# A change to a kernel

A Trainium2 kernel in Tile. Each change is traced through the code before it is run; then its result is given, and at the end why.

## The inputs

From the reference program:

~~~python
D_MODEL = 1024
BATCH = 1
SEQ = 1024
DEPTH = 2
DEC_BATCH = 8
DEC_SEQ = 1
PAST_LEN = 2048
PAGE_SIZE = 128
HEAD_DIM = 64
SELF_WIDTH = 3 * D_MODEL // 4
N_HEADS_FOX = SELF_WIDTH // HEAD_DIM
N_HEADS_DIFF = SELF_WIDTH // (2 * HEAD_DIM)
N_MEM = 256
N_HEADS_MEM = 4
MEM_WIDTH = D_MODEL - SELF_WIDTH
MEM_HEAD_DIM = MEM_WIDTH // N_HEADS_MEM
D_FF = -(-8 * D_MODEL // (3 * 256)) * 256
ROPE_THETA = 10000.0
Q_BLOCK = 128
NORM_EPS = 1e-6
NEG_INF = -1e30
N_FOX = (DEPTH + 1) // 2
N_DIFF = DEPTH // 2
FOX_IN = 3 * SELF_WIDTH + N_HEADS_FOX + MEM_WIDTH
DIFF_IN = 3 * SELF_WIDTH + MEM_WIDTH
POOL_NUM, POOL_DEN = 5, 4
FORGET_BIAS_INIT = 2.0
kernel_name = 'fox_diff_memory_hybrid_step'
~~~

The reference program's inputs, by name, type and shape:

~~~text
x_prompt: float32 [1, 1024, 1024]
x_sample: float32 [8, 1, 1024]
cache_fox_k: float32 [1, 160, 128, 12, 64]
cache_fox_v: float32 [1, 160, 128, 12, 64]
cache_fox_logf: float32 [1, 160, 128, 12]
cache_diff_k: float32 [1, 160, 128, 6, 128]
cache_diff_v: float32 [1, 160, 128, 6, 128]
cache_mem_k: float32 [2, 8, 256, 4, 64]
cache_mem_v: float32 [2, 8, 256, 4, 64]
page_table: int32 [8, 16]
mem_prompt: float32 [1, 256, 1024]
w_in_fox: float32 [1, 1024, 2572]
b_f_fox: float32 [1, 12]
w_in_diff: float32 [1, 1024, 2560]
lam_q1: float32 [1, 64]
lam_k1: float32 [1, 64]
lam_q2: float32 [1, 64]
lam_k2: float32 [1, 64]
g_subln: float32 [1, 128]
g_pre_mix: float32 [2, 1024]
g_post_mix: float32 [2, 1024]
g_pre_ffn: float32 [2, 1024]
g_post_ffn: float32 [2, 1024]
g_mem: float32 [2, 1024]
w_mem_kv: float32 [2, 1024, 512]
w_out: float32 [2, 1024, 1024]
w_gate_up: float32 [2, 1024, 5632]
w_down: float32 [2, 2816, 1024]
~~~

## The kernel

This version passes the check below. Parts that the changes do not touch are left out, as marked.

~~~python
import math
from collections import deque
from contextlib import ExitStack, nullcontext
import concourse.bass as bass
import concourse.tile as tile
from concourse import mybir
from concourse._compat import with_exitstack
F32 = mybir.dt.float32
F32R = mybir.dt.float32r
I32 = mybir.dt.int32
AF = mybir.ActivationFunctionType
ALU = mybir.AluOpType
# ... lines 13 to 15 left out
SW = 768
# ... lines 17 to 36 left out
THIRDS = ((0, 3, 384), (3, 3, 384), (6, 2, 264))
class Tags:
    def __init__(self, pool, bufs, alias=None):
        self.pool, self.bufs, self.alias = pool, bufs, alias or {}
    def tile(self, shape, dt, name=None, tag=None):
        tag = self.alias.get(tag, tag)
        return self.pool.tile(shape, dt, name=name, tag=tag, bufs=self.bufs.get(tag, 2))
# ... lines 44 to 46 left out
class Pinned:
    def __init__(self, tc):
        self.tc, self.eng, self.last, self.now = tc, tc.nc.tensor, None, 0.0
    def pin(self, ins, columns):
        if self.last is not None:
            self.tc.add_manual_dep(
                ins.ins, self.last,
                mybir.DependencyInfo(mybir.DependencyClass.NoSync, mybir.DependencyReason.DATA), reason="order",
            )
        self.last = ins.ins.name
        self.now += columns / 2400
    def matmul(self, out, w, x, **k):
        n = math.prod(x.shape[1:])
        self.pin(self.eng.matmul(out, w, x, **k), max(n, 256) if x.dtype == F32R else 2 * max(2 * n, 256))
# ... lines 61 to 65 left out
class Step:
    def __init__(self, tc, io, ctx):
# ... lines 68 to 76 left out
        cp = self.const = ctx.enter_context(tc.tile_pool(name="const", bufs=1))
        self.xpool = ctx.enter_context(tc.tile_pool(name="xpool", bufs=1))
        self.wpool = ctx.enter_context(tc.tile_pool(name="wpool", bufs=1))
        self.dec = Tags(
            ctx.enter_context(tc.tile_pool(name="dec", bufs=1)),
# ... lines 82 to 87 left out
        self.pt = cp.tile([1, 128], I32, name="pt")
# ... lines 89 to 96 left out
    def load_constants(self):
# ... lines 98 to 102 left out
        nc.sync.dma_start(self.pt, table.rearrange("(o n) -> o n", o=1))
# ... lines 104 to 110 left out
    def bank(self, tag, name, n=512):
        return self.ps.tile([128, n], F32, name=name, tag=tag, bufs=self.banks[tag])
    def phase(self, cx, name, banks):
        self.banks = banks
        self.ps = cx.enter_context(self.tc.tile_pool(name=name, bufs=1, space=PSUM, reuse_waits="tile"))
# ... lines 116 to 121 left out
    def d3(self, name, n=768):
        return self.dec.tile([128, 792], F32, name=name, tag="d3")[:, :n]
    def hi(self, out, src):
        self.nc.scalar.activation(out, src, AF.Copy)
    def lo(self, out, src, hi, eng=None):
        (eng or self.nc.vector).tensor_tensor(out, src, hi.bitcast(F32), op=ALU.subtract)
    def wunit(self, wp, src, n, name, pairs=False, step=4):
# ... lines 129 to 131 left out
        for i in range(8 // step):
            pool = wp.pools[i % len(wp.pools)]
            raw = pool.tile([128, step, n], F32, name=f"r_{name}{i}", tag="wraw")
            self.last_w = nc.sync.dma_start(raw, src[:, step * i : step * i + step, :]).ins
            h = pool.tile([128, step, n], F32R, name=f"h_{name}{i}", tag="whi")
# ... lines 137 to 145 left out
    def wcols(self, wp, w, c0, n, name, pairs=False, step=4):
        return self.wunit(wp, w[:, c0 : c0 + n].rearrange("(k p) c -> p k c", p=128), n, name, pairs, step)
# ... lines 148 to 177 left out
    def later(self, make):
        got = []
        def part():
            if not got:
                got.append(make())
            return got[0]
        return Part([lambda: part().makers[0]()], [lambda: part().ticks[0]()])
# ... lines 185 to 238 left out
    def cols(self, x, c0, n):
        return lambda k, j: x[:, k, j, c0 : c0 + n]
# ... lines 241 to 246 left out
        t = pool.tile([128, cols], F32, name=name, tag="st")
# ... lines 248 to 253 left out
    def sumsq(self, pool, src, r, junk, name):
        ss = pool.tile([128, 1], F32, name=name, tag="st")
        self.nc.scalar.activation(junk[:r], src, AF.Square, accum_out=ss[:r])
        return ss
    def norm(self, pool, h, r, g, xn, name, junk=None):
        ss = self.sumsq(pool, h[:r], r, xn if junk is None else junk, f"ss_{name}")
        rs = self.rstd(pool, ss[:r], r, D, f"rs_{name}")
        self.nc.vector.scalar_tensor_tensor(xn[:r], h[:r], rs[:r], g[:r], op0=ALU.mult, op1=ALU.mult)
    def to_x(self, xn, r, x, c0, name):
        for k0 in (0, 4):
            tv = self.b1(f"xt_{name}{k0}").rearrange("p (k t) -> p k t", t=128)
            for k in range(4):
                self.pe.transpose(tv[:, k, :r], xn[:r, (k0 + k) * 128 : (k0 + k + 1) * 128], self.ident[:r, :r])
            for c, o in x(tv, k0):
                self.hi(o[:, :, 0, c0 : c0 + r], c[:, :, :r])
                self.lo(o[:, :, 1, c0 : c0 + r], c[:, :, :r], o[:, :, 0, c0 : c0 + r])
    def rows(self, ti):
        return 128 if ti < 8 else 8
    def xtile(self, t, name):
        n = THIRDS[t][2]
        return self.xpool.tile([128, 8, 2, n], F32R, name=name, tag="x" + "ABC"[t])
    def load_h(self, pool, ti, src, name):
        h = pool.tile([128, D], F32, name=name, tag="nat")
        r = self.rows(ti)
        self.nc.sync.dma_start(h[:r], src(ti))
        return h
    def finish_tile(self, pool, acc, o, ti, hsrc, hdst, g_post, g_pre, x, name, wait, row=None):
        nc = self.nc
        r = self.rows(ti)
        h = self.load_h(pool, ti, hsrc, f"h_{name}")
        y = pool.tile([128, D], F32, name=f"yn_{name}", tag="nat")
        if row is None:
            yp = self.b2(f"y_{name}")
            for k in range(8):
                self.pe.transpose(yp[:r, k * 128 : (k + 1) * 128], acc(k)[:, o : o + r], self.ident)
            ss = self.sumsq(pool, yp[:r], r, y, f"sy_{name}")
            self.hi(y[:r], yp[:r])
            row = y
        else:
            ss = self.sumsq(pool, row[:r], r, y, f"sy_{name}")
        rs = self.rstd(pool, ss[:r], r, D, f"ry_{name}")
        nc.vector.scalar_tensor_tensor(y[:r], row[:r], rs[:r], g_post[:r], op0=ALU.mult, op1=ALU.mult)
        nc.vector.tensor_tensor(h[:r], h[:r], y[:r], op=ALU.add)
        nc.sync.dma_start(hdst(ti), h[:r])
        if x is not None:
            self.norm(pool, h, r, g_pre, y, name)
            yield wait
            self.to_x(y, r, lambda tv, k0: [(tv, x[:, k0 : k0 + 4])], o, name)
    def q_split(self, src, n, c0, qq, ql):
        nc = self.nc
        part = lambda a, e, c: a[64 * e : 64 * e + 64, c : c + n]
        for e in range(2):
            same = part(qq[e], e, c0)
            nc.scalar.activation(same, part(src, e, 0), AF.Copy, scale=0.125)
# ... lines 308 to 314 stand in the diff
        part = lambda a, e, c: a[64 * e : 64 * e + 64, c : c + n]
        for e in range(2):
            self.hi(part(kk[e], e, c0), part(src, e, 0))
        for e in range(2):
            self.lo(part(kk[e], 1 - e, c0), part(f, e, 0), part(kk[e], e, c0))
    def to_nat(self, src, nt, name):
        tp = self.b1(name).rearrange("p (k t) -> p k t", t=128)
# ... lines 322 to 335 stand in the diff
        return ap[:, :w] if w <= 512 else ap[:, :w].rearrange("p (a b) -> p a b", a=2)
    def peaks(self, pool, s, last, bias, name):
        nc = self.nc
        nm = pool.tile([128, 1], F32, name=f"nm_{name}", tag="sm")
        if last is not None:
            nc.vector.tensor_tensor(last, last, self.mask, op=ALU.add)
        self.last_v = nc.vector.tensor_tensor_reduce(
            out=s, in0=s, in1=bias, scale=-1.0, scalar=3e38, op0=ALU.add, op1=ALU.min, accum_out=nm
        ).ins.name
        return nm
    def causal(self, zm, w):
        if w <= 512:
            return zm[:, 640 - w :]
        h = w // 2
        return bass.AP(tensor=zm.tensor, offset=zm.offset, ap=[list(zm.ap[0]), [640 - h, 2], [1, h]])
    def weights(self, pool, s, nm, w, l, name):
        n = 512 if w <= 512 else 1024
        p = pool.tile([128, n], F32, name=f"p_{name}", tag="pS" if n == 512 else "p")
        self.nc.scalar.activation(
            self.two(p, w), s, AF.Exp, bias=nm, scale=-1.0, accum_out=l
        )
        return p
    def to_keys(self, pool, tp, n, name):
        t = pool.tile([128, 512], F32, name=f"pt_{name}", tag="pt")
        self.n_t += 1
        if self.n_t % self.vshare == 0:
            self.nc.vector.tensor_copy(t[:, :n], tp[:, :n])
        else:
            self.nc.scalar.activation(t[:, :n], tp[:, :n], AF.Copy)
        return t
    def mem_part(self, pool, qq, ql, kk, vs, e, blocks, t0, dst, name):
        nc = self.nc
        name = f"{name}{e}{blocks[0]}"
        nb = len(blocks)
        got = {}
        sm = lambda n: pool.tile([128, 2], F32, name=f"{n}_{name}", tag="sm")
        def make():
# ... lines 373 to 383 stand in the diff
            p = got["p"] = pool.tile([128, 512], F32, name=f"p_{name}", tag="pS")
            for i in range(nb):
                nc.scalar.activation(
                    p[:, i * 256 : i * 256 + 256], s[:, i], AF.Exp, bias=nm[:, i : i + 1], accum_out=l[:, i : i + 1]
                )
            nc.vector.reciprocal(rl[:, :nb], l[:, :nb])
            got["r"] = rl
        def tick():
            tp = self.b1(f"tp_{name}")
            for i in range(2 * nb):
                self.pe.transpose(tp[:, i * 128 : i * 128 + 128], got["p"][:, i * 128 : i * 128 + 128], self.ident)
            pt = self.to_keys(pool, tp, 256 * nb, name)
            def use():
                for i, b in enumerate(blocks):
                    av = self.b1(f"av_{name}{i}")[:, :64]
                    for kb in range(2):
                        c = (2 * i + kb) * 128
                        self.pe.matmul(av, pt[:, c : c + 128], vs(kb, e), start=kb == 0, stop=kb == 1)
                    o = pool.tile([128, 64], F32, name=f"ao_{name}{i}", tag="ao")
                    nc.scalar.activation(o, av, AF.Copy, scale=got["r"][:, i : i + 1])
                    nc.sync.dma_start(dst(b), o)
            return use
        return Part([make], [tick])
    def self_part(self, pool, qq, ql, kk, vs, subs, qb, bias, width, done, name):
        nc = self.nc
        w = (qb + 1) * 128
        es, merge = subs
        name = f"{name}{es[0]}{qb}"
        pe, got = {}, {}
        l = pool.tile([128, 2], F32, name=f"l_{name}", tag="sm")
# ... lines 414 to 420 stand in the diff
            if merge is None:
                nc.vector.reciprocal(r[:, :1], l[:, :1])
                got["p"] = pe[0]
                return
            yield
            if i == 1:
                got["p"] = pe[0]
                f = pool.tile([128, 1], F32, name=f"f_{name}", tag="sm")
                nc.vector.reciprocal(r, l)
                nc.vector.tensor_scalar(f, r[:, 1:2], l[:, 0:1], merge, op0=ALU.mult, op1=ALU.mult)
                nc.vector.scalar_tensor_tensor(pe[0][:, :w], pe[1][:, :w], f, pe[0][:, :w], op0=ALU.mult, op1=ALU.add)
        def tick(k4):
            nk = min(4, qb + 1 - k4)
            tp = self.b1(f"tp_{name}{k4}")
            for i in range(nk):
                self.pe.transpose(
                    tp[:, i * 128 : i * 128 + 128], got["p"][:, (k4 + i) * 128 : (k4 + i + 1) * 128], self.ident
                )
            pt = self.to_keys(pool, tp, nk * 128, f"{name}{k4}")
            def use():
                if k4 == 0:
                    got["av"] = self.b1(f"av_{name}")[:, :width]
                av = got["av"]
                for i in range(nk):
                    kb = k4 + i
                    self.pe.matmul(av, pt[:, i * 128 : i * 128 + 128], vs(kb), start=kb == 0, stop=kb == qb)
                if k4 + nk > qb:
                    done(av, r[:, :1], name)
            return use
        return Part(
            [lambda i=i, e=e: make(i, e) for i, e in enumerate(es)], [lambda k=k: tick(k) for k in range(0, qb + 1, 4)]
        )
    def decode(self, l, st):
        nc, dec, io = self.nc, self.dec, self.io
        kc, vc = (io["cache_fox_k"], io["cache_fox_v"]) if l == 0 else (io["cache_diff_k"], io["cache_diff_v"])
        kc = kc.rearrange("o n t h d -> (o n) t (h d)")
        vc = vc.rearrange("o n t h d -> (o n) t (h d)")
        t3 = lambda n: self.d3(f"{n}_{l}")
        sm = lambda n, c=1: dec.tile([128, c], F32, name=f"{n}_{l}", tag=f"ds{c}")
        s = st["s"]
        s4 = s.rearrange("p (b h g) -> p b h g", b=8, g=16)
        def page(src, b, g, name):
            if st.get("sums") and len(asked) % 3 == 2:
                t = st["sums"].tile([128, 768], F32, name=f"{name}_{l}", tag="pg")
            else:
                t = t3(name)
            with ExitStack() as cx:
                for ins in (asked[-3:-2] or []) + ([self.last_w] if self.last_w else []):
                    cx.enter_context(self.tc.issue_after(ins))
                rv = nc.sync.value_load(self.pt[0:1, b * 16 + g : b * 16 + g + 1], min_val=0, max_val=159)
            asked.append(nc.sync.dma_start(t, src[bass.ds(rv, 1)].rearrange("o t d -> (o t) d")).ins)
            return t
        asked = self.asked
        for b in range(8):
            q = t3(f"qb{b}")
            nc.sync.dma_start(q, st["qscr"][b : b + 1, :].broadcast_to([128, 768]))
            if l == 0:
                sb = sm("sb", 192).rearrange("p (h g) -> p h g", g=16)
# ... lines 479 to 496 left out
        snew = sm("snew")
        nc.vector.tensor_reduce(snew[:96], q96, axis=AX, op=ALU.add)
        if l == 0:
            lf96 = sm("lf96")
# ... lines 501 to 503 left out
        rl = sm("rl")
# ... lines 505 to 509 left out
        else:
            nh = 6
            c = sm("c")
# ... lines 513 to 523 left out
            pn = sm("pn")
# ... lines 525 to 537 left out
        def total(b, acc):
            tp = self.b2(f"act{b}_{l}")
            for hp in range(6):
                self.pe.transpose(
                    tp[:, hp * 128 : hp * 128 + 128], acc[:, hp * 128 : hp * 128 + 128], self.ident
# ... lines 543 to 576 left out
        tmp = sm("tmp", 48)
# ... lines 578 to 592 left out
    def decode_memory(self, l, st):
        nc, dec, io = self.nc, self.dec, self.io
        t3 = lambda n: self.d3(f"{n}_{l}")
        sm = lambda n, c=1: dec.tile([128, c], F32, name=f"{n}_{l}", tag=f"ds{c}")
        smT = st["smT"]
        mk, mv = io["cache_mem_k"][l], io["cache_mem_v"][l]
        smem = sm("smem", 64)
# ... lines 600 to 611 left out
        rl = sm("rlm")
# ... lines 613 to 621 left out
        def gather(b, v):
            op = self.b1(f"opm{b}_{l}")
            for hp in range(2):
                self.pe.matmul(
                    op[:, hp : hp + 1], v[:, 0, hp * 128 : hp * 128 + 128], self.ones[:, :1], start=True, stop=True
# ... lines 627 to 646 left out
    def fox_bias(self, s, pool):
        nc, io = self.nc, self.io
        G = pool.tile([128, 1536], F32, name="G", tag="G")
        with self.tc.issue_after(self.last_w):
            nc.gpsimd.indirect_dma_start(
                out=G, out_offset=None, in_=io["cache_fox_logf"].rearrange("o n t h -> (o n) (t h)"),
                in_offset=bass.IndirectOffsetOnAxis(ap=self.ptc[:, 0:1], axis=0),
            )
        Gv = G.rearrange("p (t h) -> p h t", h=12)
        tt = pool.tile([128, 12], F32, name="tt", tag="tt")
        nc.vector.tensor_reduce(tt, Gv, axis=AX, op=ALU.add)
        s4 = s.rearrange("p (b h g) -> p b h g", b=8, g=16)
        yield 20.0
        for h0 in range(0, 12, 4):
# ... lines 661 to 663 left out
            lt = pool.tile([128, 512], F32, name=f"lt{h0}", tag="pS")
            wm = pool.tile([128, 512], F32, name=f"wm{h0}", tag="pS")
            nc.scalar.activation(lt, tp.rearrange("p h t -> p (h t)"), AF.Copy)
            for h in range(4):
                nc.vector.tensor_scalar(
                    wm[:, h * 128 : h * 128 + 128], self.m2, tt[:, h0 + h : h0 + h + 1], None, op0=ALU.mult
# ... lines 670 to 678 left out
    def small_softmax(self, dec, s, s3, nc_, snew, name):
        nc = self.nc
        sm = lambda n: dec.tile([128, 1], F32, name=f"{n}_{name}", tag="ds1")
# ... lines 682 to 687 left out
        m = sm("m")
# ... lines 689 to 704 left out
        lsum, pnew = sm("ls"), None
        if snew is None:
            nc.vector.tensor_copy(lsum[:nc_], lp[:nc_, :1])
        else:
            pnew = sm("pnew")
            d = sm("dn")
# ... lines 711 to 714 left out
    def memory_norm(self, l, pool, st):
        nc, io = self.nc, self.io
        tg = Tags(pool.pool, pool.bufs, {"nat": "p", "gb": "u4"})
        g = self.gbcast(tg, io["g_mem"][l : l + 1], f"gm{l}")
        x = st["mx"] = [pool.tile([128, 2, 2, 256], F32R, name=f"xm{l}{i}", tag="u4") for i in range(4)]
        for ti in range(2):
# ... lines 721 to 726 left out
            self.to_x(xn, 128, lambda tv, k0: [(tv[:, 2 * i : 2 * i + 2], x[k0 // 2 + i]) for i in range(2)], ti * 128, f"m{l}{ti}")
    def memory_kv(self, l, wp, pool, st):
# ... lines 729 to 731 left out
        def natural(c, f):
            tp = self.to_nat(f, 2, f"mn{l}{c}")
            cs = slice((c % 2) * 128, (c % 2) * 128 + 128)
# ... lines 735 to 739 left out
        def block(c):
            x = st["mx"]
            if c == 0:
                kk = pool.tile([128, 4, 256], F32R, name=f"mkk{l}", tag="u4")
                st["mkk"] = [kk[:, h] for h in range(4)]
                st["mv"] = pool.tile([128, 2, 256], F32, name=f"mv{l}", tag="u4")
# ... lines 746 to 748 left out
            f = pool.tile([128, 384], F32, name=f"mf{l}{c}", tag="kvf")[:, :256]
# ... lines 750 to 755 left out
    def fox_gates(self, w_in, wp, pool, xs, st):
# ... lines 757 to 790 left out
        def block(t):
# ... lines 792 to 796 left out
            tl = lambda nm, c, tag: pool.tile([128, c], F32, name=f"{nm}{t}", tag=tag)[:12, :n]
            z, e, u = tl("fz", 384, "kvf"), tl("fe", 512, "pS"), tl("fu", 512, "pt")
# ... lines 799 to 808 left out
            nc.vector.tensor_tensor(u, u, d, op=ALU.mult)
            nc.vector.tensor_tensor(u, u, e, op=ALU.mult)
            nc.vector.scalar_tensor_tensor(z, z, 0.0, u, op0=ALU.min, op1=ALU.subtract)
            self.spawn(after(t, t0, nt, z), 18.0)
            self.beat()
        return [lambda t=t: block(t) for t in range(3)]
    def rope(self, pool, ps, n, t, st, name):
        nc = self.nc
        f = pool.tile([128, 384], F32, name=f"rf_{name}", tag="kvf")
        sw = pool.tile([128, 384], F32, name=f"rs_{name}", tag="rsw")
        c0 = THIRDS[t][0] * 128
        nc.vector.stream_shuffle(sw[:, :n], ps[:, :n], [i ^ 1 for i in range(32)])
        nc.vector.tensor_tensor(f[:, :n], ps[:, :n], st["cos"][:, c0 : c0 + n], op=ALU.mult)
        nc.gpsimd.tensor_tensor(sw[:, :n], sw[:, :n], st["sin"][:, c0 : c0 + n], op=ALU.mult)
        nc.vector.tensor_tensor(f[:, :n], f[:, :n], sw[:, :n], op=ALU.add)
        return f
    def sample_q(self, l, w_in, wp, xs, st):
        nc = self.nc
        got = []
        def block(u):
            if not got:
                got.append(self.d3(f"qs{l}")[:8])
            q = got[0]
            w = self.wcols(wp, w_in, u * 256, 256, f"qs{l}{u}", step=2)
            qp = self.bg(f"qs{l}{u}")
            for k in range(8):
                wh, wl = w(k)
                for i, (a, j) in enumerate(((wh, 0), (wh, 1), (wl, 0))):
                    self.pe.matmul(
                        qp[:8, :256], xs[2][:, k, j, 256:264], a, start=(k == 0 and i == 0), stop=(k == 7 and i == 2)
                    )
            nc.vector.tensor_scalar(q[:, u * 256 : u * 256 + 256], qp[:8, :256], 0.125, None, op0=ALU.mult)
            if u == 2:
                rows(q)
        def rows(q):
            if l == 1:
                t = [self.d3(f"qt{l}{i}")[:8] for i in range(2)]
                c = st["rs"].unsqueeze(1)
                v = lambda a, i: a.rearrange("p (h e d) -> p h e d", e=2, d=32)[:, :, i, :]
                cos, sin = (c[:, :, i * 32 : i * 32 + 32].to_broadcast([8, 12, 32]) for i in range(2))
                nc.vector.tensor_tensor(v(t[0], 0), v(q, 0), cos, op=ALU.mult)
                nc.vector.tensor_tensor(v(t[0], 1), v(q, 1), cos, op=ALU.mult)
                nc.vector.tensor_tensor(v(t[1], 0), v(q, 1), sin, op=ALU.mult)
                nc.vector.tensor_tensor(v(t[1], 1), v(q, 0), sin, op=ALU.mult)
                nc.vector.tensor_tensor(v(q, 0), v(t[0], 0), v(t[1], 0), op=ALU.subtract)
                nc.vector.tensor_tensor(v(q, 1), v(t[0], 1), v(t[1], 1), op=ALU.add)
            nc.sync.dma_start(st["qscr"], q)
        return [lambda u=u: block(u) for u in range(3)]
    def mixer(self, l, xs, st, begin):
        nc, io, tc = self.nc, self.io, self.tc
        w_in = io["w_in_fox"][0] if l == 0 else io["w_in_diff"][0]
        self.lag, self.ahead, self.vshare = LAG[l], AHEAD[l], VSHARE[l]
# ... lines 861 to 872 stand in the diff
            ks = lambda t: THIRDS[t][2] if t < 2 else 256
            rs = [{} for _ in range(6)]
            def weights(hp, a, t):
                return self.wcols(wp, w_in, a * SW + hp * 128, 128, f"w{l}{hp}{a}{t}", l == 1 and a < 2)
            def early():
                rs[0]["w"] = weights(0, 0, 0)
            ready = begin(Tags(main.pool, main.bufs, {"nat": "u4", "gb": "u4"}), early)
            def qkt(nm):
                return [main.tile([128, 1024], F32R, name=f"{nm}{l}{e}", tag="u4") for e in range(2)]
            ok, ov = (io["fox_k_prompt"], io["fox_v_prompt"]) if l == 0 else (io["diff_k_prompt"], io["diff_v_prompt"])
            oks, ovs = (io["fox_k_sample"], io["fox_v_sample"]) if l == 0 else (io["diff_k_sample"], io["diff_v_sample"])
            ok, ov = (a[0, 0].rearrange("(t p) h d -> p t (h d)", p=128) for a in (ok, ov))
            oks, ovs = (a[0, :, 0].rearrange("b h d -> b (h d)") for a in (oks, ovs))
            def mem_project(c, thirds, made):
                w = self.wcols(wp, w_in, off + c * 128, 128, f"qm{l}{c}{thirds[0]}")
                for t in thirds:
# ... lines 889 to 898 stand in the diff
                    made[c, t] = qq, ql
                    if t == 2:
                        qs = main.tile([128, 8], F32, name=f"qms{l}{c}", tag="s8")
                        nc.vector.tensor_scalar(qs, ps[:, 256:264], 0.125, None, op0=ALU.mult)
                        self.spawn(sample_rows(qs, nm, [st["qmscr"][:, c * 128 : c * 128 + 128]]), 3.0)
                    self.beat()
            def sample_rows(src, nm, dsts, pairs=False):
                tq = self.b1(f"ts{nm}")
                self.pe.transpose(tq[:8, :128], src, self.ident)
                sn = main.tile([8, 128], F32, name=f"sn{nm}", tag="n8")
                if pairs:
                    nc.vector.tensor_copy(self.paired(sn), self.paired(tq[:8, :128], True))
                else:
                    nc.vector.tensor_copy(sn, tq[:8, :128])
                for d in dsts:
                    nc.sync.dma_start(d, sn)
                return
                yield
            def mem_parts(c, t, made):
                vs = lambda kb, e: st["mv"][:, kb, (2 * c + e) * 64 : (2 * c + e) * 64 + 64]
                t0, nt, _ = THIRDS[t]
                def part(e, blocks):
                    c0 = SW + c * 128 + e * 64
                    return self.mem_part(
                        main, *made[c, t], st["mkk"][2 * c : 2 * c + 2], vs, e, blocks, t0,
                        lambda i: st["mN"][i][:, c0 : c0 + 64], f"m{l}{c}",
                    )
                groups = [tuple(range(t0 + i, t0 + min(i + 2, nt))) for i in range(0, nt, 2)]
                return [self.later(lambda e=e, g=g: part(e, g)) for g in groups for e in range(2)]
            def natural(a, t, hp, f, r):
                t0, nt, _ = THIRDS[t]
                nm = f"{l}{hp}{a}{t}"
                cs = slice(hp * 128, hp * 128 + 128)
                tp = self.to_nat(f, nt, f"tn{nm}")
                nat = r["v"][:, t0 : t0 + nt] if a == 2 else main.tile([128, 3, 128], F32, name=f"nat{nm}", tag="nt")[:, :nt]
                if l == 1 and a == 1:
                    nc.scalar.activation(self.paired(nat), self.paired(tp[:, :nt], True), AF.Copy)
                else:
                    nc.scalar.activation(nat, tp[:, :nt], AF.Copy)
                nc.sync.dma_start((ok if a == 1 else ov)[:, t0 : t0 + nt, cs], nat)
                if a == 2 and t == 2:
                    nc.vector.tensor_copy(st["vsT"][:, hp], f[:, 256:264])
                if t == 2:
                    yield from sample_rows(
                        f[:, 256:264], nm, [oks[:, cs], st["kscr"][:, cs]] if a == 1 else [ovs[:, cs]],
                        l == 1 and a == 1,
                    )
                return
                yield
            def project(hp, r, units=(0, 1, 2), thirds=(0, 1, 2)):
                for a in units:
                    if a == 2 and "v" not in r:
                        r["v"] = main.tile([128, 8, 128], F32, name=f"v{l}{hp}", tag="u4")
                    elif a == 1 and "kk" not in r:
# ... lines 953 to 959 stand in the diff
                        t0, _, n = THIRDS[t]
                        nm = f"{l}{hp}{a}{t}"
                        if a == 0:
                            n = ks(t)
                        src = ps = self.bg(f"g{nm}")
                        self.mm3(ps, w, self.cols(xs[t], 0, n), 128, n, self.beat)
                        if a < 2 and l == 1:
                            src = self.rope(main, ps, n, t, st, nm)
                        if a == 0:
                            self.q_split(src, n, t0 * 128, r["qq"], r["ql"])
                        else:
                            if src is ps:
                                f = main.tile([128, 384], F32, name=f"f{nm}", tag="kvf")
                                nc.scalar.activation(f[:, :n], ps[:, :n], AF.Copy)
                            else:
                                f = src
                            if a == 1:
                                self.k_split(src, f, ks(t), t0 * 128, r["kk"])
                            self.spawn(natural(a, t, hp, f, r), 4.0 if src is ps else RD)
                        self.beat()
            norms = []
            turns = (4, 0, 5, 1, 6, 2, 7, 3)
            def parts(hp, r, blocks=turns, by_row=False):
                if l == 1:
                    vs = lambda kb: r["v"][:, kb]
                    def done(av, rl, name, qb):
                        o = main.tile([128, 128], F32, name=f"ao_{name}", tag="ao")
                        nc.scalar.activation(o, av, AF.Copy, scale=rl)
                        t = main.tile([128, 128], F32, name=f"at_{name}", tag="at")
                        ss = main.tile([128, 1], F32, name=f"ss_{name}", tag="sm")
                        nc.scalar.activation(t, o, AF.Square, accum_out=ss)
                        def norm():
                            rs = self.rstd(main, ss, 128, 128, f"rs_{name}", behind=self.last_v)
                            yield HN[1]
                            r = nc.vector.scalar_tensor_tensor(o, o, rs, st["gsub"], op0=ALU.mult, op1=ALU.mult)
                            self.order(r, self.last_v)
                            nc.sync.dma_start(st["mN"][qb][:, hp * 128 : hp * 128 + 128], o)
                        norms.append(norm())
                        self.spawn(norms[-1], HN[0])
                    return [
                        self.self_part(
                            main, r["qq"], r["ql"], r["kk"], vs, ((0, 1), st["nlam"]), qb, lambda e, w: self.causal(st["zm"], w), 128,
                            lambda *a, qb=qb: done(*a, qb), f"d{hp}",
                        )
                        for qb in blocks
                    ]
                rows = r.setdefault("rows", [None, None])
                order = [(e, qb) for qb in blocks for e in range(2)] if by_row else [(e, qb) for e in range(2) for qb in blocks]
                def bias(e, w):
                    if rows[e] is None:
                        rows[e] = main.tile([128, 1024], F32, name=f"bc{hp}{e}", tag="u4")
                        nc.sync.dma_start(
                            rows[e], st["c8"][2 * hp + e : 2 * hp + e + 1, :].broadcast_to([128, 1024])
                        )
                    return self.two(rows[e], w)
                def put(av, rl, name, e, qb):
                    o = main.tile([128, 64], F32, name=f"ao_{name}", tag="ao")
                    nc.scalar.activation(o, av, AF.Copy, scale=rl)
                    c0 = hp * 128 + e * 64
                    nc.sync.dma_start(st["mN"][qb][:, c0 : c0 + 64], o)
                return [
                    self.self_part(
                        main, r["qq"], r["ql"], r["kk"], lambda kb, e=e: r["v"][:, kb, 64 * e : 64 * e + 64],
                        ((e,), None), qb, bias, 64, lambda *a, e=e, qb=qb: put(*a, e, qb), f"f{hp}",
# ... lines 1024 to 1029 stand in the diff
                tab = [main.tile([128, 1032], F32, name=f"tab{i}", tag=f"tab{i}") for i in range(2)]
                for i in range(2):
                    nc.sync.dma_start(tab[i], io["c_rope"][i])
                st["cos"], st["sin"] = tab
                zm = st["zm"] = main.tile([128, 640], F32, name="zm", tag="zm")
                nc.gpsimd.memset(zm[:, :512], 0.0)
                nc.vector.tensor_copy(zm[:, 512:], self.mask)
                gsub = st["gsub"] = main.tile([128, 128], F32, name="gsub", tag="gsub")
                nc.sync.dma_start(gsub, io["g_subln"][0:1].broadcast_to([128, 128]))
                nc.vector.tensor_scalar(gsub, gsub, 1.0 - st["lam_init"], None, op0=ALU.mult)
            norm = self.memory_norm(l, main, st)
            work = {
                "n": [lambda: self.complete(norm)], "q": self.sample_q(l, w_in, wp, xs, st),
                "m": self.memory_kv(l, wp, main, st), "f": self.fox_gates(w_in, wp, main, xs, st) if l == 0 else [],
                "a": [lambda a=a: project(0, rs[0], (a,), FIRST[l][0]) for a in (0, 1, 2)],
                "b": [lambda a=a: project(0, rs[0], (a,), FIRST[l][1]) for a in (0, 1, 2)],
                "s": [lambda: self.spawn(norm)], "r": [lambda: ready(2)],
            }
            for step in FIRST[l][2]:
                work[step].pop(0)()
            self.settle()
            if l == 0:
                self.spawn(self.fox_bias(st["s"], main), 0.0)
            wp.even = True
            self.pace = PACE[l][0]
            self.spawn(self.decode(l, st), 8.0, IDLE)
            for hp in range(5):
                self.begin(parts(hp, rs[hp]), 36)
                project(hp + 1, rs[hp + 1])
                self.rest()
                self.settle()
            made, mA = {}, []
            def first():
                for norm in norms:
                    self.complete(norm)
                mA.append(self.xtile(0, f"mt{l}0"))
                tg = Tags(main.pool, main.bufs, {"nat": "u4"})
                self.gather(tg, l, 0, lambda j, c: mA[0][:, :, j, c], st, 2.0, 0.0)
            todo = parts(5, rs[5], (2, 0, 1), True) + mem_parts(0, 0, made) + mem_parts(1, 0, made)
            todo += [Part([], [lambda: first])]
            for c in range(2):
                todo += mem_parts(c, 1, made) + mem_parts(c, 2, made)
            todo += parts(5, rs[5], (4, 3, 5, 6, 7), True)
            self.begin(todo, 24 + 4 * OUTS)
            mem_project(0, (0,), made)
            mem_project(1, (0,), made)
            mem_project(0, (1, 2), made)
            mem_project(1, (1, 2), made)
            while not mA:
                self.beat()
            self.settle()
            yA = self.xpool.tile([128, 8, 2, 384], F32, name=f"yo{l}0", tag="xB")
            st["mA"], st["aA"] = mA[0], lambda d: yA[:, d, 0, :]
# ... lines 1083 to 1085 left out
    def lam(self, pool, st):
        nc, io, cp = self.nc, self.io, self.const
        lam_init = st["lam_init"] = 0.8 - 0.6 * math.exp(-0.3)
        lq = pool.tile([128, 384], F32, name="lq", tag="kvf")[:, :256].rearrange("p (a d) -> p a d", d=64)
# ... lines 1090 to 1110 left out
    def merged(self, pool, l, t, i, put, st):
        ti = THIRDS[t][0] + i
        c = slice(i * 128, i * 128 + 128)
# ... lines 1114 to 1116 left out
        for k0 in (0, 4):
            tp = self.b1(f"mp{l}{ti}{k0}").rearrange("p (k t) -> p k t", t=128)
            for k in range(4):
                self.pe.transpose(tp[:, k, :], mn[:, (k0 + k) * 128 : (k0 + k) * 128 + 128], self.ident)
            hi, lo = (put(j, c)[:, k0 : k0 + 4] for j in range(2))
            self.hi(hi, tp)
            self.lo(lo, tp, hi)
    def gather(self, pool, l, t, put, st, delay=0.0, step=3.0):
# ... lines 1125 to 1135 left out
    def finish(self, pool, acc, t, hsrc, hdst, gp, gq, x, nm, delay=3.0, step=6.5, wait=13.0, rows=None):
        t0, nt, _ = THIRDS[t]
        for i in range(nt + (t == 2)):
            self.spawn(
                self.finish_tile(pool, acc, i * 128, t0 + i, hsrc, hdst, gp, gq, x, f"{nm}{t}{i}", wait, rows and rows(i)),
# ... lines 1141 to 1220 left out
    def run(self):
# ... lines 1222 to 1225 left out
        def scr(key):
            def f(ti):
                if (key, ti) not in hscr:
                    hscr[key, ti] = tc.dram_tile([self.rows(ti), D], F32, name=f"h_{key}_{ti}")
# ... lines 1230 to 1232 left out
        def first(pool, early):
            later, hs = [], []
            for ti in range(9):
                h = pool.tile([128, D], F32, name=f"hx{ti}", tag="nat")
                hs.append(h)
                with self.tc.issue_after(self.last_x) if ti else nullcontext():
                    self.last_x = nc.sync.dma_start(h[: self.rows(ti)], xin(ti)).ins
# ... lines 1240 to 1248 left out
            def normed(ti):
                self.norm(pool, hs[ti], self.rows(ti), g, hs[ti], f"x{ti}", self.b2(f"xsq{ti}"))
                return hs[ti]
            def step():
# ... lines 1253 to 1257 left out
                self.to_x(
                    xns[ti], self.rows(ti), lambda tv, k0: [(tv, xs[t][:, k0 : k0 + 4])],
# ... lines 1260 to 1275 left out
        for l in range(2):
            st = {
                "s": self.dec.tile([128, 1536], F32, name=f"s_{l}", tag="s"),
# ... lines 1279 to 1290 left out
            xf, xn, acc, rows = {}, {}, {}, {}
            with ExitStack() as cx:
                self.phase(cx, f"pf{l}", FFN)
                wp = Weights(
                    self.wpool, cx.enter_context(tc.tile_pool(name=f"wf{l}", bufs=1, reuse_waits="tile"))
                )
                pool = Tags(
                    cx.enter_context(tc.tile_pool(name=f"f{l}", bufs=1, reuse_waits="tile")),
# ... lines 1299 to 1324 left out
                for t in range(2):
                    a = pool.tile([128, 6, 512], F32, name=f"fa{l}{t}", tag=f"acc{t}")
                    acc[t] = lambda d, a=a: a[:, d, :]
                    rows[t] = lambda i, a=a: a[:, 2 * i : 2 * i + 2, :].rearrange("p u c -> p (u c)")
# ... lines 1329 to 1342 left out
                def done(t, pool, gp, gq, *a, l=l, xn=xn, acc=acc, rows=rows, h1=h1, h2=h2):
                    xn[t] = self.xtile(t, f"xi{l + 1}{t}") if l == 0 else None
                    self.finish(pool, acc[t], t, h1, h2, gp, gq, xn[t], f"f{l}", *a, rows=rows.get(t))
# ... lines 1346 to 1368 left out
    Step(tc, io, ctx).run()
_INS = [
    "x_prompt", "x_sample", "cache_fox_k", "cache_fox_v", "cache_fox_logf", "cache_diff_k", "cache_diff_v",
    "cache_mem_k", "cache_mem_v", "page_table", "mem_prompt", "w_in_fox", "b_f_fox", "w_in_diff",
    "lam_q1", "lam_k1", "lam_q2", "lam_k2", "g_subln", "g_pre_mix", "g_post_mix", "g_pre_ffn", "g_post_ffn",
    "g_mem", "w_mem_kv", "w_out", "w_gate_up", "w_down",
]
_OUTS = [
    ("y_prompt", (1, 1024, 1024)), ("y_sample", (8, 1, 1024)),
    ("fox_k_prompt", (1, 1, 1024, 12, 64)), ("fox_v_prompt", (1, 1, 1024, 12, 64)), ("fox_logf_prompt", (1, 1, 1024, 12)),
    ("fox_k_sample", (1, 8, 1, 12, 64)), ("fox_v_sample", (1, 8, 1, 12, 64)), ("fox_logf_sample", (1, 8, 1, 12)),
    ("diff_k_prompt", (1, 1, 1024, 6, 128)), ("diff_v_prompt", (1, 1, 1024, 6, 128)),
    ("diff_k_sample", (1, 8, 1, 6, 128)), ("diff_v_sample", (1, 8, 1, 6, 128)),
    ("mem_k_prompt", (2, 1, 256, 4, 64)), ("mem_v_prompt", (2, 1, 256, 4, 64)),
]
def _constants():
    import numpy as np
    f = np.float32
    i = np.arange(128)
    mats = np.zeros((128, 6, 128), f)
    mats[:, 0] = np.eye(128)
    mats[:, 1] = 1.0
    mats[:, 2] = np.where(i[None, :] <= i[:, None], 0.0, NEG)
    mats[:, 3] = i[:, None] <= i[None, :]
    mats[:, 4] = i[:, None] > i[None, :]
    b, g = i // 16, i % 16
    mats[:, 5] = (b[:, None] == b[None, :]) & (g[:, None] > g[None, :])
    small = np.zeros((96, 176), f)
    r = np.arange(96)
    rb, rh = r // 12, r % 12
    c = np.arange(48)
    small[:, :48] = (rb[:, None] == (c % 8)[None, :]) & ((rh // 2)[:, None] == (c // 8)[None, :])
    small[:, 48:] = (rh % 2)[:, None] == (i // 64)[None, :]
    par = np.zeros((128, 2), f)
    par[:, 0] = i % 2 == 0
    par[:, 1] = i % 2 == 1
    inv = np.power(np.float64(10000.0), (-np.arange(0, 64, 2, dtype=f) / f(64)).astype(np.float64)).astype(f)
    pos = np.concatenate([np.arange(1024), np.full(8, 2048)]).astype(f)
    ang = (pos[None, :] * inv[:, None]).astype(f).astype(np.float64)
    cos, sin = np.cos(ang).astype(f), np.sin(ang).astype(f)
    rope = np.zeros((2, 128, 1032), f)
    m = (i % 64) // 2
    rope[0] = cos[m]
    rope[1] = np.where(i[:, None] % 2 == 0, -sin[m], sin[m])
    rope_s = np.tile(np.concatenate([cos[:, 1024], sin[:, 1024]])[None], (8, 1))
    return {
        "c_mats": mats, "c_small": small, "c_par": par, "c_rope": rope,
        "c_rope_s": np.ascontiguousarray(rope_s),
    }
def kernel(**inputs):
    import numpy as _np
    import concourse.bacc as _bacc
# ... lines 1421 to 1427 stand in the diff
    for name, a in given.items():
        a = _np.ascontiguousarray(a)
        arrays[f"in_{name}_dram"] = a
        io[name] = nc.dram_tensor(f"in_{name}_dram", a.shape, _mybir.dt.from_np(a.dtype), kind="ExternalInput").ap()
    for i, (name, shape) in enumerate(_OUTS):
        io[name] = nc.dram_tensor(f"out_{i}_dram", shape, F32, kind="ExternalOutput").ap()
    with _tile.TileContext(nc, schedule_with_timeline_sim=True) as tc:
        hybrid_step(tc, io)
    r = _run(nc, [arrays], core_ids=[0])
    return tuple(r.results[0][f"out_{i}_dram"] for i in range(len(_OUTS)))
~~~

## The check

Each version is built for the chip and then run in the instruction-level simulator with its race detector on. The run must end, and the outputs must be finite and agree with the reference within bounds. A version can fail by a data race, a semaphore race, a deadlock, NaN or inf, wrong values, a read of memory that it has not written, or a refusal by the build. The simulator fills memory that was never written with NaN and refuses most reads of bytes that still belong to an earlier tile. Tile gives a tile its slot at its first write; tiles of one tag take their slots in the order in which the code first writes them, while other ready work may be reordered; a deadlock over slots is found when the kernel is built.

## Change 1, to the kernel above

~~~diff
--- before.py
+++ after.py
@@ -308,7 +308,7 @@
             nc.sync.dma_start(part(qq[e], 1 - e, c0).bitcast(F32), same.bitcast(F32))
         for e in range(2):
             nc.vector.scalar_tensor_tensor(
-                part(ql, e, c0), part(src, e, 0), 0.125, part(qq[e], e, c0).bitcast(F32),
+                part(ql[e], e, c0), part(src, e, 0), 0.125, part(qq[e], e, c0).bitcast(F32),
                 op0=ALU.mult, op1=ALU.subtract,
             )
     def k_split(self, src, f, n, c0, kk):
@@ -322,14 +322,13 @@
         for i in range(nt):
             self.pe.transpose(tp[:, i, :], src[:, i * 128 : (i + 1) * 128], self.ident)
         return tp
-    def scores(self, qq, ql, kk, e, qb, w, name):
+    def scores(self, qq, ql, kk, qb, w, name):
         s = self.b2(name) if w > 512 else self.b1(name)
         segs = [(0, 0, w)] if w <= 512 else [(0, 0, w // 2), (512, w // 2, w // 2)]
-        rows = slice(64 * e, 64 * e + 64)
         q = slice(qb * 128, qb * 128 + 128)
         for o, k0, n in segs:
             self.pe.matmul(s[:, o : o + n], qq[:, q], kk[:, k0 : k0 + n], start=True, stop=False)
-            self.pe.matmul(s[:, o : o + n], ql[rows, q], kk[rows, k0 : k0 + n], start=False, stop=True)
+            self.pe.matmul(s[:, o : o + n], ql[:, q], kk[:, k0 : k0 + n], start=False, stop=True)
         view = s[:, :w] if w <= 512 else s.rearrange("p (a b) -> p a b", a=2)[:, :, : w // 2]
         return view, s[:, segs[-1][0] + segs[-1][2] - 128 : segs[-1][0] + segs[-1][2]]
     def two(self, ap, w):
@@ -373,11 +372,10 @@
             self.n_s += 1
             s = (self.b1(f"s_{name}") if self.n_s % 2 else self.b2(f"s_{name}")[:, :512])
             s = s.rearrange("p (q k) -> p q k", k=256)[:, :nb]
-            rows = slice(64 * e, 64 * e + 64)
             for i, b in enumerate(blocks):
                 q = slice((b - t0) * 128, (b - t0) * 128 + 128)
                 self.pe.matmul(s[:, i], qq[e][:, q], kk[e], start=True, stop=False)
-                self.pe.matmul(s[:, i], ql[rows, q], kk[e][rows], start=False, stop=True)
+                self.pe.matmul(s[:, i], ql[e][:, q], kk[e], start=False, stop=True)
             nm, l, rl = sm("nm"), sm("l"), sm("rl")
             nc.vector.tensor_reduce(nm[:, :nb], s, axis=AX, op=ALU.max, negate=True)
             yield
@@ -414,7 +412,7 @@
         r = pool.tile([128, 2], F32, name=f"r_{name}", tag="sm")
         def make(i, e):
             b = bias(e, w)
-            s, last = self.scores(qq[e], ql, kk[e], e, qb, w, f"s_{name}{e}")
+            s, last = self.scores(qq[e], ql[e], kk[e], qb, w, f"s_{name}{e}")
             nm = self.peaks(pool, s, last if merge is None else None, b, f"{name}{e}")
             yield
             pe[i] = self.weights(pool, s, nm, w, l[:, i : i + 1], f"{name}{e}")
@@ -861,12 +859,12 @@
         with ExitStack() as cx:
             self.phase(cx, f"pm{l}", MIXER)
             wp = Weights(self.wpool)
-            bufs = {"u4": 13, "p": 2, "pS": 2, "G": 1, "tt": 1}
+            bufs = {"u4": 12, "p": 2, "pS": 2, "G": 1, "tt": 1}
             if l == 1:
-                bufs = {"u4": 14, "p": 3, "pS": 3, "tab0": 1, "tab1": 1, "gsub": 1, "zm": 1}
+                bufs = {"u4": 13, "p": 3, "pS": 3, "tab0": 1, "tab1": 1, "gsub": 1, "zm": 1}
             main = Tags(
                 cx.enter_context(tc.tile_pool(name=f"at{l}", bufs=1, reuse_waits="tile")),
-                {**bufs, "kvf": 7 - 3 * l, "pt": 3 - l, "sm": 16, "st": 8},
+                {**bufs, **{f"ql{i}{e}": 1 for i in range(2) for e in range(2)}, "kvf": 7 - 3 * l, "pt": 3 - l, "sm": 16, "st": 8},
                 {"rsw": "kvf", "nt": "kvf"},
             )
             off = 3 * SW + (12 if l == 0 else 0)
@@ -889,10 +887,11 @@
                     n = THIRDS[t][2]
                     nm = f"qm{l}{c}{t}"
                     tag = "u4" if l and len(made) % 2 else "kvf"
-                    qq, ql = [
-                        [main.tile([128, 384], F32R, name=f"q{i}{nm}", tag=tag) for i in range(2)],
-                        main.tile([128, 384], F32R, name=f"ql{nm}", tag=tag),
-                    ]
+                    qq = [main.tile([128, 384], F32R, name=f"q{i}{nm}", tag=tag) for i in range(2)]
+                    low = main.tile([128, 2, 384], F32R, name=f"ql{nm}", tag="u4")
+                    ql = [low[:, e] for e in range(2)]
+                    for e in range(2):
+                        nc.gpsimd.memset(ql[e][64 - 64 * e : 128 - 64 * e].bitcast(F32), 0.0)
                     ps = self.bg(nm)
                     self.mm3(ps, w, self.cols(xs[t], 0, n), 128, n, self.beat)
                     self.q_split(ps, ks(t), 0, qq, ql)
@@ -953,7 +952,7 @@
                         r["kk"] = qkt(f"kk{hp}")
                     elif a == 0 and "qq" not in r:
                         r["qq"] = qkt(f"qq{hp}")
-                        r["ql"] = main.tile([128, 1024], F32R, name=f"ql{l}{hp}", tag="u4")
+                        r["ql"] = lows[hp % 2]
                     w = r.pop("w", None) or weights(hp, a, thirds[0])
                     for t in thirds:
                         ready(t)
@@ -1024,6 +1023,10 @@
                     )
                     for e, qb in order
                 ]
+            lows = [[main.tile([128, 1024], F32R, name=f"ql{l}{i}{e}", tag=f"ql{i}{e}") for e in range(2)] for i in range(2)]
+            for low in lows:
+                for e in range(2):
+                    nc.gpsimd.memset(low[e][64 - 64 * e : 128 - 64 * e].bitcast(F32), 0.0)
             self.begin([])
             if l == 1:
                 self.lam(main, st)
@@ -1421,7 +1424,7 @@
     import concourse.tile as _tile
     from concourse import mybir as _mybir
     from concourse.bass_utils import run_bass_kernel_spmd as _run
-    nc = _bacc.Bacc("TRN2", target_bir_lowering=False, num_devices=1)
+    nc = _bacc.Bacc("TRN2", target_bir_lowering=False, num_devices=1, dynamic_dma_scratch_size=4096)
     arrays, io = {}, {}
     given = {n: inputs[n] for n in _INS}
     given.update(_constants())
~~~

### Trace

1. Hunks in order.
   - `q_split` writes `ql[e]` rows 64e to 64e+63 instead of one shared `ql`.
   - `scores` drops `e` and contracts all 128 rows of `ql` with `kk`.
   - `mem_part` does the same.
   - `self_part` passes `ql[e]`.
   - The pool: tag `u4` goes 13→12 (l=0) and 14→13 (l=1), and four new tags `ql00` to `ql11` get one slot each.
   - `mem_project`: `ql` becomes two views of a `[128, 2, 384]` tile `low` in `u4`, half of each view cleared.
   - `project` takes `lows[hp % 2]`.
   - `lows` is created and cleared before `self.begin([])`.
   - `Bacc` gets `dynamic_dma_scratch_size=4096`.

2. Does the wider contraction keep the value? `q_split` puts high q in `qq[e]` rows e and a DMA copy in rows 1-e. `k_split` puts high k in `kk[e]` rows e and low k in rows 1-e. The first matmul gives qh·kh + qh·kl. The old second one gave ql·kh over 64 rows. The new one adds rows 1-e, where `ql[e]` should be 0 against low k, which is finite and written by `self.lo(part(kk[e], 1 - e, c0), ...)`. The sum is unchanged if the zeros are there.

3. Are the zero rows the right ones? `64 - 64 * e : 128 - 64 * e` gives 64:128 for e=0 and 0:64 for e=1. `part(ql[e], e, c0)` writes 0:64 and 64:128. Together all 128 rows are covered, with no overlap. For `lows` the memset spans 1024 columns. For `low[:, e]` it spans 384 columns, while `ks(2)` writes 256 and blocks 6 and 7 read columns 0 to 255. Every byte read is written first.

4. Are operands legal? GpSimd clears SBUF only, with 64 partitions starting at 0 or 64, through an F32 view of 4-byte elements. The DMA in `q_split` already uses such views for `qq`. Zero has the same bits in either format. The vector operation reads PSUM `src` once and SBUF `qq[e]`, so it has one PSUM tensor input, with starts 64e on each. Matmul operands both start at partition 0 with K=128. `start=True` then `stop=True` on the same columns is kept, so accumulation flags do not move.

5. Are all callers converted? `self_part` hands `ql[e]`; `parts` passes `r["ql"]`, now a list. `mem_part` indexes `ql[e]`, and `made[c, t] = qq, ql` holds two views. `project` reads the closure name `lows` only when called, after its assignment; the code handed to `begin` as `early` calls only `weights`. No old two-argument use is printed.

6. Can a persistent `lows` be overwritten while in use? hp=0 takes pair 0. In the loop trip hp=0, `parts(0)` reads pair 0 while `project(1)` writes pair 1; `self.rest()` and `self.settle()` follow. Trip 1: `parts(1)` reads pair 1 and `project(2)` writes pair 0, whose readers were emitted in trip 0. Trip 4: `project(5)` writes pair 1, last read by `parts(3)`. The last reads are `parts(5)` on pair 1. The framework tracks write-after-read on the tile and waits. The zero halves are never rewritten. Between memset on GpSimd and the PE read there is a tracked dependency on the tile. This ordering holds.

7. Space, per partition. The new tags are 4 × 4096 = 16384 bytes. One `u4` slot less is −4096. The scratch falls from the 16 KiB that the Trainium skill's SBUF page gives as the descriptor carveout to 4096, which is −12288. The net is 16384 − 4096 − 12288 = 0 in both layers. `low` takes 2 × 384 × 4 = 3072 bytes, under a `u4` slot of 4096. No slot grows.

8. Is a 4 KiB scratch too small? The printed SWDGE load with many rows is the gather of `G`: 128 rows of 6144 bytes. The Trainium skill says a descriptor is 16 bytes, so 4096 bytes hold 256 per partition, and rings spread over 16 partitions per side. 128 rows fit. The page and weight loads printed go through `nc.sync`, which uses no such ring. A minimum enforced by the builder is not shown.

9. Slots of `u4` in the hp loop, l=0, where `mkk` and `mv` stay held. Before: 13 − 2 = 11; current head 6 + row 1 + next `qq`, `ql` 3 = 10, and `kk` needs releases. Now: 12 − 2 = 10; current 5 + row 1 + `qq` 2 + `kk` 2 = 10, and `v` needs a release. That is looser. In l=1: 13 − 2 = 11 against 5 + 5 = 10, which fits.

10. Start phase, l=0: nine `hx` tiles and one gain tile make 10, then `qq` 2 makes 12 of 12; before it was `qq` 2 and `ql` 1, 13 of 13. Before the first `ql` there is one slot less. Memory norm adds 1 + 4, which with 10 exceeded 13 too, so releases already had to come through. The exact order is in left-out constants `FIRST`.

11. Tail, l=0: 12 − 2 − 5 − 2 bias rows = 3 free; before 13 − 2 − 6 − 2 = 3. The old `kvf` use was three tiles per unit in 7 slots, so unit n already needed unit n−2's readers. Two `low` tiles outstanding plus one gather tile fit in 3.

12. Tail, l=1: 13 − 2 − 5 = 6 free. Unit 0 takes 1, unit 1 takes 3, unit 2 takes 1, unit 3 takes 3. Previously unit 2 needed unit 0's release in `kvf` (4 slots, 3 each), so unit 0 is gone. At unit 3 the count is 3 + 1 + 3 = 7 if nothing of unit 1 is released. Does that deadlock? It does only if the last reader of each of unit 1's tiles is emitted later than unit 3. `mem_parts(1, 0)` directly follows `mem_parts(0, 0)` in `todo`, and unit 2 brings another full projection of beats before unit 3. One tile's release suffices. The pace depends on left-out lines, so a risk remains but no cycle is shown.

13. Weighing: arithmetic, zero coverage, reuse ordering and bytes close. The riskiest new access is the full-row read of `ql[e]`, closed by the memset of the complementary half. The remaining doubt is slot pressure on `u4` in layer 1's tail and an unseen scratch minimum. The forecast is a pass.

Verdict before the run: it passes the check (chance of passing: 75 in 100).

### Result

The version passed the check. It also gave the right result on a Trainium2 chip.

## Why change 1 passed

A near version deadlocked:

~~~text
DeadlockException: Deadlock detected!
Tile ql1qm012_7267 (needed by I-7269, InstMemset from kernel.py::893) is waiting for a slot of tag 'u4' of pool 'at0' (bufs=12); all of that tag's slots are held by bc50_6507, bc51_6525, kk500_5733, kk501_5734, mkk0_708, mv0_709, ql0qm011_7108, ql0qm012_7266, ql1qm011_7109, qq500_5445, qq501_5446, v05_6106.
Tile kp5_3_0_7797 (needed by I-7807, InstDMACopy from kernel.py::469) is waiting for a slot of tag 'd3' of pool 'dec' (bufs=3); all of that tag's slots are held by kp5_1_0_7619, kp5_2_0_7707, qb5_0_7532.
[cut]
~~~

From that version to this one:

~~~diff
--- before.py
+++ after.py
@@ -889,5 +889,6 @@
                     tag = "u4" if l and len(made) % 2 else "kvf"
                     qq = [main.tile([128, 384], F32R, name=f"q{i}{nm}", tag=tag) for i in range(2)]
-                    ql = [main.tile([128, 384], F32R, name=f"ql{i}{nm}", tag="u4") for i in range(2)]
+                    low = main.tile([128, 2, 384], F32R, name=f"ql{nm}", tag="u4")
+                    ql = [low[:, e] for e in range(2)]
                     for e in range(2):
                         nc.gpsimd.memset(ql[e][64 - 64 * e : 128 - 64 * e].bitcast(F32), 0.0)
~~~

The tight place is tag `u4` in layer 0's tail. Of 12 slots, nine hold `mkk0`, `mv0`, `v05`, two `kk50` halves, two `qq50` halves and bias rows `bc50`, `bc51`. Three remain for the low parts that `mem_project` makes.

The near version took two slots per unit: `ql = [main.tile([128, 384], F32R, ...) for i in range(2)]`. Units `qm011` and `qm012` alive together need four. The message shows exactly that: `ql0qm011`, `ql1qm011` and `ql0qm012` fill the last three, and `ql1qm012`, first written by the `InstMemset`, waits. The scores of unit `qm011`, whose completion would free a slot, likely stand behind that projection in the tensor engine's pinned order. The `d3` wait in `dec` is likely a consequence.

Here `low = main.tile([128, 2, 384], F32R, ...)` puts both halves in one tile of 3072 bytes, within the 4096-byte slot. Two live units take two slots and one stays free. The views `low[:, e]` keep the zeroed complementary rows, so the 128-row product adds only zero times a finite low key.

The rule, from the check's text and the message: a tile needs a free slot of its tag at its first write, and a cycle of such waits fails the build.

The trace in hindsight. The forecast was right, and step 11 decides it: 12 − 2 − 5 − 2 = 3 free slots, with two `low` tiles fitting.

Step 12 is false in "so unit 0 is gone". That held for three `kvf` tiles per even unit. Now an even unit takes two, and 2 + 2 fills the four `kvf` slots, so `kvf` no longer forces unit 0 out. With unit 0 alive the `u4` count at unit 3 is 1 + 3 + 1 + 3 = 8 against 6, needing two releases, not one.

Step 4 is false for layer 1's self heads: there `src` is the SBUF tile that `rope` returns, so the vector operation has two SBUF inputs and none from PSUM. Both start at partition 64e, so it stays legal.

Step 10 rests on the left-out `FIRST`, step 12 on unseen pacing, and step 8 leaves the builder's scratch minimum open. The pass settles all three for this build, and the chip run gave right results with the smaller scratch.

To carry over. When a change moves per-unit tiles into a shared tag or splits one into two, count the long-lived holders at the tightest phase and multiply slots per unit by the units alive together. Recount also the old tag, whose slot limit may have forced the earlier releases.
